# Hybrid layer: adaptive norm, convolution, block attention and squared-ReLU feed-forward

A Trainium2 kernel in Tile, and a series of changes to it. Each change is traced through the code, then its result is given.

The kernel records its instructions in an `Order` object, which plans a schedule and emits them, while dependencies between accesses of a tile and the slots of the pools order the engines. Each fp32 product of the feed-forward part is built in `mm3` from high and low `F32R` parts, with weights loaded by DMA, split on ScalarE and VectorE, and multiplied on TensorE. The feed-forward part uses a seven-product block scheme: `outcome` stores split activations and their sums to the `gd` tensors in DRAM, `load` fetches them, and `blocks` yields the matching weight sums to `seven`. The last block of the second half goes through `four`, which multiplies the plain operands in `quads`. Jobs queued in `waiting` gate each quarter of a row, add the residual and, except for the last quarter, write sums of squares to `ssum`, which `finish` reduces before it scales and stores the row.

## The inputs

The reference program's inputs, by name, type and shape:

~~~text
x: float32 [1, 512, 2048]
c: float32 [1, 2048]
w_ada: float32 [1, 2048, 12288]
b_ada: float32 [1, 12288]
norm1_g: float32 [1, 2048]
w_in: float32 [1, 2048, 5656]
conv_w: float32 [1, 3, 1024]
conv_b: float32 [1, 1024]
cmp_pe_k: float32 [1, 32, 128]
cmp_pe_v: float32 [1, 32, 128]
cmp_w1_k: float32 [1, 4096, 256]
cmp_w2_k: float32 [1, 256, 128]
cmp_w1_v: float32 [1, 4096, 256]
cmp_w2_v: float32 [1, 256, 128]
gnorm_conv_g: float32 [1, 1024]
gnorm_attn_g: float32 [1, 1024]
w_out: float32 [1, 2048, 2048]
norm2_g: float32 [1, 2048]
w_ff1: float32 [1, 2048, 8192]
w_ff2: float32 [1, 8192, 2048]
normf_g: float32 [2048]
~~~

## The kernel

This version passes the check below. Parts that the changes do not touch are left out, as marked.

~~~python
import math
from itertools import cycle
from contextlib import ExitStack
import concourse.bass as bass
import concourse.tile as tile
from concourse import mybir
from concourse._compat import with_exitstack
F32 = mybir.dt.float32
F32R = mybir.dt.float32r
BF16 = mybir.dt.bfloat16
AF = mybir.ActivationFunctionType
OP = mybir.AluOpType
AX = mybir.AxisListType
P = 128
T = 512
D = 2048
NK = D // P
HD = 128
NG = 2
NR = 4
NQ = T // P
NCMP = (T - 32) // 16 + 1
EPS = 1e-6
NEG = -1e30
SCALE = HD ** -0.5
BLOB = 1072
SLOT = 1024
NMAIN = 29
NSIDE = 7
NWA = 8
NBANK = 6
NLATE = 14
NATT = 3
NGATE = 6
NWARM = 3
SLACK = 4.0
MARGIN = 6.0
FAST = 378e3
V_BADA, V_N1, V_CW, V_CB, V_GC, V_GA, V_N2, V_C, V_ID, V_END = \
    0, 96, 112, 136, 144, 152, 160, 176, 192, 320
C_COS, C_SIN, C_MASK, C_CMASK, C_ROW, C_END = 0, 512, 1024, 1152, 1280, 1281
M_SH1, M_SC1, M_G1, M_SH2, M_SC2, M_G2 = range(6)
W_A, W_F, W_V, W_T = 64, 128, 134, 256
def weave(ap, m):
    names = " ".join("xyz"[:len(ap.shape) - 2])
    return ap.rearrange(f"p {names} (a b i) -> p {names} a i b", b=2, i=m)
def plainly(ap, m):
    names = " ".join("xyz"[:len(ap.shape) - 2])
    return ap.rearrange(f"p {names} (a i b) -> p {names} a i b", b=2, i=m)
def by_block(ap, pattern="p (r b i) -> p r i b"):
    return ap.rearrange(pattern, b=2, i=W_A)
class Order:
    RATE = 340e3
# ... lines 54 to 67 left out
        def __init__(self, order, name, real):
            self.order, self.name, self.real = order, name, real
        def __getattr__(self, op):
            def record(*args, **kw):
                self.order.record(self.name, op, getattr(self.real, op), args, kw)
            return record
    @staticmethod
    def extent(ap):
        pat = list(ap.ap)
        if ap.space == bass.MemoryType.DRAM:
            return ap.name, ap.offset, ap.offset + sum((n - 1) * abs(s) for s, n in pat)
        if ap.space == bass.MemoryType.PSUM:
            return ap.name, 0, T
        lo = ap.offset % pat[0][0] if pat[0][0] else ap.offset
        return ap.name, lo, lo + sum((n - 1) * abs(s) for s, n in pat[1:])
    @staticmethod
    def width(ap):
        n = 1
        for _, c in list(ap.ap)[1:]:
            n *= c
        return n
# ... lines 89 to 159 left out
    def keep(self, tile):
        self.kept.add(tile.name)
    def emit(self):
        nodes = self.nodes
        t, ideal, fixed, best = 0.0, {}, None, None
        for x in nodes:
            if x.eng == "tensor" and not x.loose:
                ideal[x.i] = t
                t += x.cost
            for i in x.preds:
                nodes[i].succs.append(x.i)
        for n in range(self.passes):
            total, out = self.plan(ideal, t, fixed)
            if best is None or total < best[0]:
                best = total, [(x.begin, x.i) for x in out]
            ideal = {x.i: x.begin for x in nodes if x.eng == "tensor" and not x.loose}
            t = total
            fixed = sorted(ideal, key=lambda i: (ideal[i], i)) if n % 2 == 0 else None
        self.total = best[0], sum(x.cost for x in nodes if x.eng == "tensor"), t
        for begin, i in best[1]:
            nodes[i].begin = begin
        prev = None
        for _, i in sorted(best[1]):
            ins = self.tc.keep_in_program_order(nodes[i].call())
            if nodes[i].born:
                if prev is not None:
                    self.tc.add_manual_dep(
                        ins.ins, prev.ins.name,
                        mybir.DependencyInfo(mybir.DependencyClass.NoSync, mybir.DependencyReason.DATA),
                        reason="slot order")
                prev = ins
# ... lines 191 to 277 left out
def hybrid_layer(ctx: ExitStack, tc: tile.TileContext, a, out):
    nc = tc.nc
    PSUM = bass.MemoryType.PSUM
    consts = ctx.enter_context(tc.tile_pool(name="consts", bufs=1))
    small = ctx.enter_context(tc.tile_pool(name="small", bufs=4))
    mainp = ctx.enter_context(tc.tile_pool(name="mainp", bufs=NMAIN))
    dram = ctx.enter_context(tc.tile_pool(name="dram", bufs=1, space=bass.MemoryType.DRAM))
    front = ExitStack()
    attc = front.enter_context(tc.tile_pool(name="attc", bufs=1))
    stage = front.enter_context(tc.tile_pool(name="stage", bufs=2))
    def slot(dtype=F32, name="m"):
        return mainp.tile([P, SLOT], dtype, name=name, tag="m")
    def pair(dtype=F32, name="m"):
        return slot(dtype, name)[:, :2 * T].rearrange("p (a b) -> p a b", a=2)
# ... lines 292 to 295 left out
    ts = [small.tile([P, T], F32, name="t", tag="t", bufs=5) for _ in range(5)]
    scr, temps = ts[0].bitcast(BF16), cycle(ts[1:])
    accums = cycle([small.tile([P, T], F32, name="sacc", tag="acc2k", bufs=2) for _ in range(2)])
    wraw = cycle([stage.tile([P, BLOB + 16], F32, name="raw", bufs=3) for _ in range(3)])
    whl = cycle([[stage.tile([P, BLOB + 16], F32R, name=n) for n in ("wh", "wl")] for _ in range(2)])
    accs = cycle([small.tile([P, 2], F32, name="acc") for _ in range(4)])
    def temp(shape=(P, T), dtype=F32, name=None):
        t = next(temps)[:, :math.prod(shape[1:])].bitcast(dtype)
        if len(shape) == 4:
            return t.rearrange("p (a b c) -> p a b c", b=shape[2], c=shape[3])
        return t if len(shape) == 2 else t.rearrange("p (a b) -> p a b", b=shape[2])
    def accum(name=None):
        return next(accums)
    class lane:
        def __init__(self, n):
            self.n = n
        def __enter__(self):
            self.n, order.lane = order.lane, self.n
        def __exit__(self, *_):
            order.lane = self.n
    class floating:
        def __enter__(self):
            order.loose = True
        def __exit__(self, *_):
            order.loose = False
    def weights(src, cols=1024, spare=False):
        raw = next(wraw)[:, :cols]
        nc.sync.dma_start(out=raw, in_=src)
        wh, wl = (slot(F32R, name="sw") for _ in range(2)) if spare else next(whl)
        wh, wl = wh[:, :cols], wl[:, :cols]
        nc.scalar.activation(wh, raw, AF.Copy)
        nc.vector.tensor_tensor(out=wl, in0=raw, in1=wh.bitcast(F32), op=OP.subtract)
        return wh, wl
    def split(dst, src):
        nc.scalar.activation(dst[:, 0], src, AF.Copy)
        nc.vector.tensor_tensor(out=dst[:, 1], in0=src, in1=dst[:, 0].bitcast(F32), op=OP.subtract)
    def mm3_low(ps, lh, ll, rh, rl, start, stop):
        nc.tensor.matmul(ps, lh, rl, start=start, stop=False)
        nc.tensor.matmul(ps, lh, rh, start=False, stop=False)
        nc.tensor.matmul(ps, ll, rh, start=False, stop=stop)
    def mm3(ps, lh, ll, rh, rl, start, stop, more=False, m=0):
        if m:
            ps, rh, rl = plainly(ps, m), weave(rh, m), weave(rl, m)
        nc.tensor.matmul(ps, lh, rh, start=start, stop=False, skip_group_check=more)
        nc.tensor.matmul(ps, lh, rl, start=False, stop=False, skip_group_check=more)
        nc.tensor.matmul(ps, ll, rh, start=False, stop=stop, skip_group_check=more)
    vec = consts.tile([P, V_END], F32, name="vec")
# ... lines 343 to 350 left out
    attc_cst = attc.tile([P, 320], F32, name="cst")
# ... lines 352 to 357 left out
    ones = consts.tile([P, P], F32, name="ones")
    nc.vector.memset(ones, 1.0)
    eps = consts.tile([P, 1], F32, name="eps")
    nc.vector.memset(eps, EPS)
    mod = consts.tile([P, 96], F32, name="mod")
    aff = consts.tile([P, 2 * NK], F32, name="aff")
    cs = [pair(name="cs") for _ in range(2)]
    sc = small.tile([P, NK], F32, name="sc", bufs=1)
# ... lines 366 to 370 left out
    nc.scalar.activation(small.tile([P, 1], F32, name="junk", bufs=1), th[:, 0:1], AF.Sqrt, scale=0.0, bias=eps)
# ... lines 372 to 375 left out
    def dot(w, i, acc, n, c=None, t=None):
        nc.vector.tensor_tensor_reduce(out=scr if t is None else t, in0=w,
                                       in1=(cs if c is None else c)[i].rearrange("p a b -> p (a b)"), scale=1.0,
                                       scalar=acc[:, 0:1] if i else vec[:, V_BADA + n:V_BADA + n + 1],
                                       op0=OP.mult, op1=OP.add,
                                       accum_out=mod[:, n:n + 1] if i else acc[:, 0:1])
# ... lines 382 to 391 left out
    def col(which, k):
        return mod[:, which * NK + k:which * NK + k + 1]
    def row_norm(bank, square, width, dst, t0=0, t1=NQ):
        total = bank()
        for t in range(t0, t1):
            nc.tensor.matmul(total[:, t:t + 1], square[:, t * P:(t + 1) * P], ones[:, 0:1],
                             start=True, stop=True)
        return row_bcast(bank, total[:, t0:t1], width, dst[:, t0 * P:t1 * P])
    def row_bcast(bank, total, width, dst):
        n = total.shape[-1]
        rs = small.tile([P, NQ], F32, name="rs", bufs=3)[:, :n]
# ... lines 403 to 408 left out
    def spread(bank, v):
        ps = bank()
        for n in range(v.shape[-1]):
            nc.tensor.matmul(ps[:, n * P:(n + 1) * P], v[:, n:n + 1].to_broadcast([P, P]), ident,
                             start=True, stop=True)
        return ps
    def modulate(x, k, which, sh):
        t = temp(name="tmod")[:, :x.shape[-1]]
        nc.scalar.activation(t, x, AF.Identity, scale=aff[:, which * NK + k:which * NK + k + 1],
                                 bias=col(sh, k))
        return t
    def scale_col(which, k, sc, g):
        nc.vector.scalar_tensor_tensor(out=aff[:, which * NK + k:which * NK + k + 1], in0=col(sc, k),
                                           scalar=1.0, in1=vec[:, g + k:g + k + 1], op0=OP.add, op1=OP.mult)
    proj = ExitStack()
    side = proj.enter_context(tc.tile_pool(name="side", bufs=NSIDE, reuse_waits="tile"))
    psp = proj.enter_context(tc.tile_pool(name="psp", bufs=8, space=PSUM))
    banks = cycle([psp.tile([P, T], F32, name="ps") for _ in range(8)])
    def bank():
        return next(banks)
# ... lines 429 to 431 left out
    def busy(x):
        nc.tensor.matmul(idle[:, :x.shape[-1]], ident, x, start=True, stop=True)
# ... lines 434 to 458 left out
    csd = [dram.tile([P, 2, T], F32, name=f"csd{i}") for i in range(2)]
# ... lines 460 to 465 left out
    def tokens(k, r):
        x = xs[k // 2][:, k % 2]
        if k < 3:
            nc.vector.scalar_tensor_tensor(out=x, in0=r, scalar=aff[:, k:k + 1], in1=x, op0=OP.mult, op1=OP.mult)
            h = side.tile([P, 2, T], F32R, name="h")
# ... lines 471 to 473 left out
        h = side.tile([P, 2, T], F32R, name="h") if k < NSIDE else pair(F32R, name="h_m")
# ... lines 475 to 477 left out
    def low(h, t, sh=None):
        if sh is None:
            nc.vector.tensor_tensor(out=h[:, 1], in0=t, in1=h[:, 0].bitcast(F32), op=OP.subtract)
        else:
            nc.vector.scalar_tensor_tensor(out=h[:, 1], in0=t, scalar=sh, in1=h[:, 0].bitcast(F32), op0=OP.add,
                                               op1=OP.subtract)
        hs.append(h)
# ... lines 485 to 507 left out
    kslc = [attc.tile([P, 2, 32 + T], F32R, name=f"kslc{g}") for g in range(NG)]
# ... lines 509 to 540 left out
    def blob(s):
        return weights(a[steps[s][0]][steps[s][1]])
# ... lines 543 to 549 left out
    nc.scalar.activation(small.tile([P, 1], F32, name="junk", bufs=1), eps, AF.Tanh)
# ... lines 551 to 618 left out
    def other():
        return next(others)
# ... lines 621 to 646 left out
    def tick():
        if background:
            try:
                with lane(-1):
                    next(background[0])
            except StopIteration:
                background.pop(0)
    def project(src, tiles):
        ps = bank()
        for half in range(2):
# ... lines 657 to 664 left out
    vcmp = attc.tile([P, NG, 2, P], F32R, name="vcmp")
# ... lines 666 to 668 left out
    attc.tile([P, 56], F32, name="fill")
# ... lines 670 to 775 left out
    gates = attc.tile([P, NQ, NG, NR, 3], F32, name="gates")
    vv, vps = {}, []
    def gate(g, t):
        return gates[:, t, g].rearrange("p r b -> p (r b)")
    def open_gate(g, t):
        nc.vector.tensor_scalar(gate(g, t), gate(g, t), 1.0, 0.5, op0=OP.add, op1=OP.mult)
    def hold(g, t, src):
        if t % 2 == 0:
            vps.append(pair(F32R, name="vv").rearrange("p h (t c) -> p h t c", t=2))
        vv[g, t] = vps[-1][:, :, t % 2]
        split(vv[g, t], src[:, :256])
    def values(g):
        pv = [both[i] for i in (4, 6, 7, 5)] if g else [bank() for _ in range(NQ)]
        for n, blk in enumerate(range(4) if g == 0 else (2, 3, 1, 0)):
# ... lines 790 to 799 left out
            if g == 0 and blk == 1:
                with floating():
                    row_norm(other, sacc, 1024, rc)
                    nc.scalar.activation(small.tile([P, 1], F32, name="junk", bufs=1), rc[:, 0:1], AF.Tanh)
# ... lines 804 to 815 left out
    def head(n):
        q = pair(F32R, name="q")
        for _ in rope_split(q, raws[n], SCALE):
            pass
        qs.append(q)
    def mixed(j):
        y = ys[j // 2][:, j % 2]
        nc.vector.scalar_tensor_tensor(out=y, in0=y, scalar=vec[:, V_GC + j:V_GC + j + 1], in1=rc,
                                       op0=OP.mult, op1=OP.mult)
        m = pair(F32R, name="mix")
        split(m, y)
        mix.append(m)
    def heads(g):
        for n in range(g * NR, g * NR + NR):
            head(n)
            yield
    def between():
        yield from heads(0)
        for j in range(8):
            mixed(j)
            if j % 2:
                yield
# ... lines 838 to 871 left out
    pa = att.enter_context(tc.tile_pool(name="pa", bufs=8, reuse_waits="tile"))
    pss = att.enter_context(tc.tile_pool(name="pss", bufs=3, space=PSUM, reuse_waits="tile"))
    psw = att.enter_context(tc.tile_pool(name="psw", bufs=2, space=PSUM, reuse_waits="tile"))
    psv = att.enter_context(tc.tile_pool(name="psv", bufs=1, space=PSUM, reuse_waits="tile"))
    pst = att.enter_context(tc.tile_pool(name="pst", bufs=2, space=PSUM, reuse_waits="tile"))
    ssq = attc.tile([P, NG, NQ], F32, name="ssq")
# ... lines 878 to 884 left out
    pws = cycle([psw.tile([P, T], F32, name="pw") for _ in range(2)])
    scores = cycle([pss.tile([P, T], F32, name="s") for _ in range(3)])
    turned = cycle([pst.tile([P, T], F32, name="pt") for _ in range(2)])
    pvs = cycle([psv.tile([P, T], F32, name="pv")])
    ps_ = cycle([pa.tile([P, T], F32, name="p") for _ in range(8)])
    tts = cycle([pa.tile([P, 2, T], F32R, name="tt", bufs=3) for _ in range(3)])
    pcs = cycle([attc.tile([P, NR + 3, 32], F32, name="pc", bufs=2) for _ in range(2)])
    srs = cycle([attc.tile([P, P], F32, name="sr")])
    cols4 = {n: cycle([small.tile([P, NR], F32, name=n) for _ in range(4)]) for n in ("nm", "sm", "cf")}
# ... lines 894 to 909 left out
    def attention(g, qb):
        L = (qb + 1) * P
# ... lines 912 to 1018 left out
    tot = small.tile([P, NQ], F32, name="tot", bufs=1)
# ... lines 1020 to 1043 left out
    ffp = ffn.enter_context(tc.tile_pool(name="ffp", bufs=2, reuse_waits="tile"))
    psf = ffn.enter_context(tc.tile_pool(name="psf", bufs=8, space=PSUM, reuse_waits="tile"))
    HT = T // 2
    rw = cycle([ffp.tile([P, 1024], F32, name="rw", bufs=6) for _ in range(6)])
    ffp.tile([P, 48], F32, name="skip", bufs=1)
    gt = cycle([ffp.tile([P, 2, 2, HT], F32R, name="gt", bufs=3) for _ in range(3)])
    raw12 = cycle([ffp.tile([P, 1024], F32, name="gt", bufs=3) for _ in range(3)])
    gb = cycle([ffp.tile([P, 2, HT], F32R, name="gb", bufs=1)])
    p1s = cycle([ffp.tile([P, HT], F32, name="p1", bufs=3) for _ in range(3)])
    sg = {t: cycle([ffp.tile([P, 1024], d, name="sg", bufs=2) for _ in range(2)])
          for t, d in (("first", F32R), ("sums", F32))}
    hl = cycle([ffp.tile([P, n], F32R, name=f"hl{n}", bufs=b) for n, b in ((2176, 2), (2128, 1))
                for _ in range(b)])
    banks = cycle([psf.tile([P, T], F32, name="pf") for _ in range(8)])
    LO, HI = slice(0, HT), slice(HT, T)
    halves = (LO, HI)
    whole = slice(0, T)
    def bankf():
        return next(banks)
    def raw_blob(src):
        raw = next(rw)
        nc.sync.dma_start(out=raw, in_=src)
        return raw
    def hl_tile(lo=0):
        t = next(hl)
        return t[:, lo:lo + 1024], t[:, lo + 1024:lo + 2048]
    def hl_split():
        t = next(hl)
        return [bass.AP(tensor=t.tensor, offset=t.offset + o, ap=[t.ap[0], [528, 2], [1, 512]]) for o in (0, 1088)]
    def columns(w, k):
        return w[:, k * P:(k + 1) * P] if len(w.shape) == 2 else w[:, k // 4, k % 4 * P:(k % 4 + 1) * P]
    def hilo(dst, src, minus=False):
        if len(dst[0].shape) == 3:
            src = src.rearrange("p (a b) -> p a b", a=2)
        if minus:
            nc.scalar.activation(dst[0], src, AF.Copy, scale=-1.0)
            nc.vector.scalar_tensor_tensor(out=dst[1], in0=src, scalar=-1.0, in1=dst[0].bitcast(F32),
                                           op0=OP.mult, op1=OP.subtract)
        else:
            nc.scalar.activation(dst[0], src, AF.Copy)
            nc.vector.tensor_tensor(out=dst[1], in0=src, in1=dst[0].bitcast(F32), op=OP.subtract)
        return dst
    def square_into(sacc, xm, c, first):
        def like(v):
            return v if len(xm.shape) == 2 else v.rearrange("p (c t) -> p c t", c=2)
# ... lines 1089 to 1104 left out
    x1d = [dram.tile([P, 2, 2, HT], F32, name=f"x1d{i}") for i in range(NK // 2)]
# ... lines 1106 to 1118 left out
    for i in range(8):
        if i < 3:
            dst = hl_tile() if i else hl_split()
        elif i == 3:
            dst = [next(sg["first"]) for _ in range(2)]
        elif i == 4:
            dst = [next(gt).rearrange("p a b c -> p (a b c)")
                   for _ in range(2)]
        else:
            dst = [slot(F32R, name="kw")[:, :1024] for _ in range(2)]
        kept.append(hilo(dst, raw_blob(a["w_oa2"][i])))
    def late_out(hf):
        ps = []
        for i in range(8):
            if i % 2 == 0:
                ps.append(bankf())
            wh, wl = kept[i]
            for k in range(8):
                mm3(ps[-1][:, halves[i % 2]], columns(wh, k), columns(wl, k), mixa[k][:, 0, halves[hf]],
                    mixa[k][:, 1, halves[hf]], k == 0, k == 7, m=W_F)
        for i in range(8):
            c = halves[hf]
            residual(ps[i // 2][:, halves[i % 2]], 8 + i, c)
            if i % 4 > 1:
                j = 4 + i // 4 * 2 + i % 2
                nc.gpsimd.dma_start(out=x1d[j][:, hf], in_=x1[j][:, hf])
    B1, U6, T5, B2, T7, B3, T4, G12 = range(8)
    r2 = accum("rc")
    tok = [[None] * 4 for _ in range(8)]
    def tslot():
        return slot(F32R, name="tk")[:, :4 * HT].rearrange("p (k h t) -> p k h t", k=2, h=2)
    def tsplit(dst, src):
        nc.scalar.activation(dst[:, :, 0], src, AF.Copy)
        nc.vector.tensor_tensor(out=dst[:, :, 1], in0=src, in1=dst[:, :, 0].bitcast(F32), op=OP.subtract)
    def sub(dst, x, y, op=OP.subtract):
        nc.vector.tensor_tensor(out=dst, in0=x, in1=y, op=op)
    def normed(i, hf):
        c = halves[hf]
        x = x1[i][:, hf]
        t = temp((P, 2, HT), name="xr")
        nc.vector.tensor_tensor(out=t, in0=x, in1=r2[:, None, c].to_broadcast([P, 2, HT]), op=OP.mult)
        for j in range(2):
            k = i // 2 * 4 + i % 2 + 2 * j
            nc.scalar.activation(x[:, j], t[:, j], AF.Identity, scale=aff[:, NK + k:NK + k + 1],
                                 bias=col(M_SH2, k))
    def half_norm(hf, dst):
        with floating():
            row_norm(bankf, sacc, D, dst, 2 * hf, 2 * hf + 2)
    def low_tokens():
        for i in range(8):
            normed(i, 0)
            b = (B1, B2)[i % 2]
            tok[b][i // 2] = tslot()
            tsplit(tok[b][i // 2], x1[i][:, 0])
    def high_tokens():
        for q in range(4):
            tok[T5][q], tok[B3][q] = tslot(), tslot()
            t5 = temp((P, 2, HT), name="t5")
            for u in range(2):
                normed(2 * q + u, 1)
            sub(t5, x1[2 * q][:, 1], x1[2 * q][:, 0])
            tsplit(tok[B3][q], x1[2 * q + 1][:, 1])
            tsplit(tok[T5][q], t5)
        for q in range(4):
            t7, u6, t4 = [temp((P, 2, HT), name="t") for _ in range(3)]
            x, y = x1[2 * q], x1[2 * q + 1]
            sub(t7, x[:, 1], y[:, 1])
            sub(u6, x[:, 0], t7)
            sub(t4, y[:, 0], u6)
            for i, t in ((T7, t7), (U6, u6), (T4, t4)):
                tok[i][q] = tslot()
                tsplit(tok[i][q], t)
    def plus(dst, x, src):
        if src is None:
            sub(dst, dst, x, OP.add)
        else:
            nc.gpsimd.dma_start(out=dst, in_=src, accum_op=OP.add)
    def operands(raw, minus=False, reset=False, have=None, add=None):
        a11, a21, a22, a12 = raw
        s1, s2 = [next(sg["sums"]) for _ in range(2)]
        sub(s1, a21, a22, OP.add)
        sub(s2, s1, a11, OP.add)
        yield hilo(hl_split() if reset else hl_tile(), a11)
        yield hilo(hl_tile(), s2)
        yield hilo(hl_tile(), s1, minus)
        yield hilo(hl_tile(), a12)
        plus(a21, a11, add and add[0])
        yield hilo(hl_tile(), a21)
        plus(s2, a12, add and add[1])
        yield hilo(hl_tile(), s2)
        yield have if have else hilo(hl_tile(), a22)
    def run(ps, w, toks, first, last, base=0, n=8, c=LO):
        wh, wl = w
        for k in range(n):
            t = toks[k // 2][:, k % 2]
            mm3(ps[:, c], columns(wh, base + k), columns(wl, base + k), t[:, 0], t[:, 1], first and k == 0, last and k == n - 1, True, W_F)
    CHAIN = {B1: ("a", True, False), U6: ("b", True, False), T5: ("c", True, False),
             B2: ("a", False, True), T7: ("b", False, False), B3: ("c", False, True),
             T4: ("b", False, True)}
    gd = [[[dram.tile([P, 2, 2, HT], F32R, name=f"g{f}_{i}_{j}") for j in range(2)] for i in range(8)]
          for f in range(8)]
    def outcome(p, x, y, zv):
        store = nc.sync if p >= 30 else nc.gpsimd
        z, v = zv
        sub(z[:, 0], x[:, 0], y[:, 1])
        sub(z[:, 1], y[:, 1], y[:, 0])
        sub(v[:, 0], z[:, 0], y[:, 0], OP.add)
        sub(v[:, 1], x[:, 1], v[:, 0])
        for src, idx in ((x, (B1, B2)), (z, (T5, T7)), (v, (U6, T4))):
            g = next(gt)
            tsplit(g, src)
            for j in range(2):
                store.dma_start(out=gd[p // 4][idx[j]][p % 4 // 2][:, p % 2].bitcast(F32), in_=g[:, j].bitcast(F32))
        for j, i in enumerate((B3, G12) if p >= 28 else (B3,)):
            g = temp((P, 2, HT), F32R, name="g12") if j else next(gb)
            split(g, y[:, j])
            store.dma_start(out=gd[p // 4][i][p % 4 // 2][:, p % 2].bitcast(F32), in_=g.bitcast(F32))
    def ff1(p):
        raw = [raw_blob(a["w_f1"][p, b]) for b in range(4)]
        ps = {}
        x, y = temp((P, 2, HT), name="gx"), temp((P, 2, HT), name="gy")
        for i, w in enumerate(operands(raw, True, p % 4 == 3, add=[a["w_f1"][p, b] for b in (0, 3)] if p < 29 else None)):
            ch, first, last = CHAIN[i]
            if first:
                ps[ch] = bankf()
            run(ps[ch], w, tok[i], first, True)
            b = ps[ch][:, :HT]
            if i == B1:
                p1 = next(p1s)
                nc.scalar.activation(p1, b, AF.Copy)
            elif i == U6:
                sub(y[:, 1], p1, b)
            elif i == T5:
                sub(y[:, 0], b, p1, OP.add)
            elif i == B2:
                nc.scalar.activation(x[:, 0], b, AF.Relu)
            elif i == T7:
                sub(y[:, 0], b, y[:, 0])
            elif i == B3:
                sub(y[:, 1], b, y[:, 1], OP.add)
                nc.scalar.activation(y, y, AF.Relu)
                nc.scalar.activation(y, y, AF.Square)
            elif i == T4:
                sub(x[:, 1], b, p1)
                nc.scalar.activation(x[:, 1], x[:, 1], AF.Relu)
        nc.scalar.activation(x, x, AF.Square)
        outcome(p, x, y, [temp((P, 2, HT), name="gz") for _ in range(2)])
    A11, A21, A22, A12 = range(4)
    NP = 2
    plan = [(p, b, i, u, 0, i == B1) for p in range(NP)
            for b, i, u in ((A11, B1, 0), (A21, B1, 1), (A12, B2, 0), (A22, B2, 1))]
    for p, blobs in ((1, (A21, A12, A22, A11)), (0, (A21, A22, A11, A12))):
        for n, b in enumerate(blobs):
            u = int(b in (A21, A22))
            plan.append((p, b, T5 if b in (A11, A21) else B3, u, 1,
                         all((c in (A21, A22)) != u for c in blobs[:n])))
    makes = {0: (5,), 2: (6,), 4: (7,), 8: (11,), 9: (14,), 10: (15,)}
    stay = {8: 5, 9: 6, 10: 7, 12: 1, 13: 3}
    made, results, firsts = {}, {}, {}
    spare = slot(name="snap")[:, :1024]
    gsums = [spare[:, j * HT:(j + 1) * HT] for j in (2, 3)]
    def make(n):
        p, b = plan[n][:2]
        if n == 1:
            dst = [next(sg["first"]) for _ in range(2)]
        elif n == 3:
            dst = [next(gt).rearrange("p a b c -> p (a b c)")
                   for _ in range(2)]
        else:
            dst = hl_tile() if n % 4 else hl_split()
        made[n] = hilo(dst, raw_blob(a["w_f1"][p, b]))
    def results_of(p):
        x, y, z, v = [temp((P, 2, HT)) for _ in range(4)]
        for u in range(2):
            nc.scalar.activation(x[:, u], results[p, u][:, LO], AF.Relu)
            sub(y[:, 1 - u], firsts[p, u], results[p, u][:, HI], OP.add)
        nc.scalar.activation(x, x, AF.Square)
        nc.scalar.activation(y, y, AF.Relu)
        nc.scalar.activation(y, y, AF.Square)
        outcome(p, x, y, (z, v))
    def gate_part(s):
        gsum, b = gsums[s // 8 % 2], s % 8
        order.margin = MARGIN
        nc.sync.dma_start(out=spare[:, :T], in_=a["w_gate"][s])
        order.margin = 0.0
        for j in range(2):
            w, c = spare[:, j * HT:(j + 1) * HT], sc[:, 2 * b + j:2 * b + j + 1]
            if b + j == 0:
                nc.vector.tensor_scalar(gsum, w, c, None, op0=OP.mult)
            else:
                nc.vector.scalar_tensor_tensor(out=gsum, in0=w, scalar=c, in1=gsum, op0=OP.mult, op1=OP.add)
    def gate_sum(n):
        total, gsum = bankf(), gsums[n % 2]
        m = M_G2 * NK + NK - NGATE + 2 * n
        for i in range(2):
            nc.tensor.matmul(total[:, i:i + 1], gsum[:, i * P:(i + 1) * P], ones[:, 0:1], start=True, stop=True)
        nc.vector.tensor_tensor(out=mod[:, m:m + 2], in0=total[:, :2], in1=vec[:, V_BADA + m:V_BADA + m + 2],
                                op=OP.add)
    def part(n):
        p, b, i, u, hf, first = plan[n]
        if hf == 0 and first:
            results[p, u] = bankf()
        run(results[p, u], made[stay.get(n, n)], tok[i], first, True, c=halves[hf])
        if i == B1:
            firsts[p, u] = spare[:, (2 * p + u) * HT:(2 * p + u + 1) * HT] if p < 2 \
                else next(p1s)
            nc.scalar.activation(firsts[p, u], results[p, u][:, LO], AF.Copy)
        for m in makes.get(n, ()):
            make(m)
# ... lines 1328 to 1343 left out
    for p in range(NP, 32):
# ... lines 1345 to 1347 left out
        for s in [s for s in range(4 * NGATE) if when[s] == p]:
            gate_part(s)
    xt = []
    base = [spare[:, j * T:(j + 1) * T] for j in range(2)]
    gdr = dram.tile([NK, P], F32, name="gdr")
    def part_of(h, t, U, u):
        return xt[4 * U + 2 * h + t][:, u * T:(u + 1) * T]
    def turned(ps, w, toks, t, c, first, last):
        for k in range(2):
            s = slice(k * T, (k + 1) * T)
            x = toks[c][:, k].rearrange("p h (i b) -> p h b i", b=2)[:, :, t]
            mm3(ps, x[:, 0], x[:, 1], w[0][:, s], w[1][:, s], first and k == 0, last and k == 1, True, W_T)
    def blocks(n):
        src = a["w_f2"][n]
        a11, a21, a22, s = [], [], [], []
        first = n < 2
        for c in range(2):
            for tiles, b in ((a21, 1), (a22, 2)):
                tiles.append(raw_blob(src[b, c]))
            s.append(next(sg["sums"]))
            sub(s[c], a21[c], a22[c], OP.add)
        for c in range(2):
            a11.append(raw_blob(src[0, c]))
        yield [hilo(hl_tile(), s[c]) for c in range(2)]
        for c in range(2):
            sub(s[c], s[c], a11[c], OP.add)
            plus(a21[c], a11[c], src[0, c] if n == 14 else None)
        yield [hilo(hl_tile(), s[c]) for c in range(2)]
        a12 = [slot(name="a12")[:, :1024] if first else next(raw12) for _ in range(2)]
        for c in range(2):
            nc.sync.dma_start(out=a12[c], in_=src[3, c])
        for c in range(2):
            plus(s[c], a12[c], None if first else src[3, c])
        for x in (a11, a21, a12, a22, s):
            yield [hilo(hl_tile(), x[c]) for c in range(2)]
    CHAIN = ((T5, "c", True), (U6, "b", True), (B1, "a", True), (T7, "b", False), (B2, "a", False),
             (T4, "b", False), (B3, "c", False))
    GOES = {U6: (1, 0, True, True), T5: (1, 1, True, True), B2: (0, 0, False, True), T7: (1, 1, False, False),
            B3: (1, 0, False, False), T4: (0, 1, False, True)}
    fb = [bankf() for _ in range(8)]
    turns = cycle(fb[6:])
    def seven(f, U):
        n = 2 * f + U
        ps = {"cba"[i] if n % 2 == 0 else "abc"[i]: fb[2 * i:2 * i + 2] for i in range(3)}
        for (i, ch, first), ws in zip(CHAIN, blocks(n)):
            some(1)
            for c, w in enumerate(ws):
                for t in range(2):
                    turned(ps[ch][t], w, tok[i], t, c, first and c == 0, c == 1)
            for t in range(2):
                b = ps[ch][t]
                if i == B1:
                    x = base[2 * U + t]
                    if f == 0:
                        nc.scalar.activation(x, b, AF.Copy)
                    else:
                        sub(x, b, x, OP.add)
                    continue
                h, u, neg, new = GOES[i]
                x = part_of(h, t, U, u)
                if new and f == 0:
                    nc.scalar.activation(x, b, AF.Copy, scale=-1.0 if neg else 1.0)
                else:
                    sub(x, x, b, OP.subtract if neg else OP.add)
    def add_base(U):
        for t in range(2):
            b = base[2 * U + t]
            for h, u, neg in ((1, 0, False), (1, 1, True), (0, 1, True)):
                x = part_of(h, t, U, u)
                sub(x, x, b, OP.subtract if neg else OP.add)
    def residual_of(h, t, U, u, xr):
        ps = next(turns)
        for i in range(4):
            nc.tensor.transpose(ps[:, i * P:(i + 1) * P], xr[i % 2][:, h, i // 2, t * P:(t + 1) * P], ident)
        return ps
    resd = dram.tile([2 * NQ, 2, P, T], F32, name="resd")
    def turn_residual(U, u):
        xr = residuals(U, u)
        for h, t in pieces:
            def job(h=h, t=t):
                r = temp(name="res")
                nc.scalar.activation(r, residual_of(h, t, U, u, xr), AF.Copy)
                nc.sync.dma_start(out=resd[4 * U + 2 * h + t, u], in_=r)
            waiting.append(job)
    def gated(x, h, t, U, u):
        sub(x, x, gate[U][:, u * T:(u + 1) * T], OP.mult)
        nc.gpsimd.dma_start(out=x, in_=resd[4 * U + 2 * h + t, u], accum_op=OP.add)
    def squares(x, h, t, n):
        nc.scalar.activation(temp(name="sq")[:, :x.shape[-1]], x, AF.Square, accum_out=ssum[2 * h + t][:, n:n + 1])
    pieces = [(h, t) for h in range(2) for t in range(2)]
    def residuals(U, u):
        xr = [slot(name="xr")[:, :1024].rearrange("p (c j t) -> p c j t", c=2, j=2) for _ in range(2)]
        for j in range(2):
            nc.sync.dma_start(out=xr[j], in_=x1d[4 * U + 2 * u + j])
        return xr
    def gate_later(U, u, last=False):
        for h, t in pieces:
            def job(h=h, t=t):
                x = part_of(h, t, U, u)
                gated(x, h, t, U, u)
                if not last:
                    squares(x, h, t, 2 * U + u)
                if (U, u) == (0, 1):
                    sub(xt[2 * h + t], xt[2 * h + t], normg[0], OP.mult)
            waiting.append(job)
    def some(n):
        for _ in range(min(n, len(waiting))):
            waiting.pop(0)()
    def four(U, u):
        src = a["w_f2"][14 + U]
        jobs = [(k, b, c) for k, b in enumerate((1, 2) if u else (0, 3)) for c in range(2)]
        if u == 0:
            ps = [next(outs) for _ in pieces]
            for k, b, c in jobs:
                w = hilo(hl_tile(), raw_blob(src[b, c]))
                for n, (h, t) in enumerate(pieces):
                    turned(ps[n], w, quads[h][k], t, c, k == c == 0, k == c == 1)
                some(2)
            for n, (h, t) in enumerate(pieces):
                x = part_of(h, t, U, u)
                sub(x, x, ps[n], OP.add)
            gate_later(U, u)
            return
        held = [hl_tile() for _ in range(3)] + [[slot(F32R, name="hw")[:, :1024] for _ in range(2)]]
        ws = [hilo(dst, raw_blob(src[b, c])) for dst, (_, b, c) in zip(held, jobs)]
        for h, t in pieces:
            ps = next(outs)
            for w, (k, b, c) in zip(ws, jobs):
                turned(ps, w, quads[h][k], t, c, k == c == 0, k == c == 1)
            some(2)
            step = HT if (h, t) == pieces[-1] else T
            for n in range(T // step):
                c = slice(n * step, (n + 1) * step)
                x, y = part_of(h, t, U, u)[:, c], temp(name="gb")[:, :step]
                sub(y, ps[:, c], gate[U][:, u * T:(u + 1) * T][:, c], OP.mult)
                sub(x, x, y, OP.add)
                squares(x, h, t, 3 + n)
            finish(h, t, 3 + T // step)
    def finish(h, t, n):
        i = 2 * h + t
        rs = small.tile([P, NQ], F32, name="rs", bufs=3)[:, :1]
        nc.vector.tensor_reduce(out=rs, in_=ssum[i][:, :n], axis=AX.X, op=OP.add)
        nc.scalar.activation(rs, rs, AF.Sqrt, scale=1.0 / D, bias=eps)
        nc.vector.reciprocal(rs, rs)
        x = xt[4 + i]
        for c in (slice(T, 2 * T), slice(0, T)) if i == 3 else (slice(0, 2 * T),):
            nc.vector.scalar_tensor_tensor(out=x[:, c], in0=x[:, c], scalar=rs[:, 0:1], in1=normg[1][:, c], op0=OP.mult,
                                           op1=OP.mult)
            nc.sync.dma_start(out=out[i][:, 1024 + c.start:1024 + c.stop], in_=x[:, c])
        x = xt[i]
        nc.scalar.activation(x, x, AF.Copy, scale=rs[:, 0:1])
        (nc.scalar if i == 3 else nc.gpsimd).dma_start(out=out[i][:, :1024], in_=x)
    def load(f, i):
        for j in range(2):
            tok[i][j] = tslot()
            nc.sync.dma_start(out=tok[i][j].bitcast(F32), in_=gd[f][i][j].bitcast(F32))
    waiting = []
    for f in range(7):
        for i, _, _ in CHAIN:
            load(f, i)
        if 2 <= f <= 5:
            turn_residual((f - 2) // 2, f % 2)
        for U in range(2):
            if f == 0:
                xt += [slot(name="xt")[:, :1024] for _ in range(4)]
                if U:
                    base += [next(temps) for _ in range(2)]
                    temps = cycle([next(temps) for _ in range(3)])
            seven(f, U)
        if f == 1:
            nc.sync.dma_start(out=gdr.rearrange("k p -> p k"), in_=mod[:, M_G2 * NK:])
    for i, _, _ in CHAIN:
        load(7, i)
    def over_tokens(src, name):
        tiles = []
        for U in range(2):
            tiles.append(slot(name=name)[:, :1024])
            nc.sync.dma_start(out=tiles[-1], in_=bass.AP(tensor=src.tensor, offset=src.offset + U * 1024, ap=[[0, P], [1, 1024]]))
        return tiles
    gate = over_tokens(gdr, "gate")
    ssum = [small.tile([P, 8], F32, name="ssum", bufs=4) for _ in range(4)]
    add_base(1)
    gate_later(1, 1, True)
    seven(7, 0)
    load(7, G12)
    quads = [[tok[B1], tok[B2]], [tok[G12], tok[B3]]]
    outs = cycle(fb[6:] + fb[2:6])
    normg = over_tokens(a["normf"], "normg")
    add_base(0)
    for u in range(2):
        gate_later(0, u)
    for u in range(2):
        four(1, u)
    order.emit()
    ffn.close()
def _stored(np, m):
    return np.arange(2 * m).reshape(m, 2).T.reshape(-1)
def _in_turn(np, m):
    return np.arange(2 * m).reshape(2, m).T.reshape(-1)
def _shape_constants(np):
# ... lines 1548 to 1557 left out
    n = np.arange(32)
    for b in range(NQ):
        ok = (16 * n[None, :] + 31 <= b * P + i[:, None]) & (n[None, :] < NCMP)
        cst[:, C_CMASK + b * 32:C_CMASK + (b + 1) * 32] = np.where(ok, 0.0, NEG)
    cst[:, C_ROW] = i >= 31
    return cst
def _layouts(np, x, c, w_ada, b_ada, norm1_g, w_in, conv_w, conv_b, cmp_pe_k, cmp_pe_v, cmp_w1_k,
             cmp_w2_k, cmp_w1_v, cmp_w2_v, gnorm_conv_g, gnorm_attn_g, w_out, norm2_g, w_ff1, w_ff2,
             normf_g):
    def tiles(w):
        k, n = w.shape
        h = k // 1024
        return w.reshape(h, 8, P, n // P, P).transpose(3, 0, 2, 1, 4).reshape(h * n // P, P, 1024)
    def cols(v):
        return v.reshape(-1, P).T
    def quads(w):
        w = w.reshape(-1, 2, 2, P, 1024)
        return np.stack([w[:, 0, 0], w[:, 1, 0], w[:, 1, 1], w[:, 0, 1]], axis=1)
    w_in = w_in[0]
    d = {"cst": _shape_constants(np)}
    xt = x[0].T.reshape(NK // 2, 2, P, T).transpose(0, 2, 1, 3)
    d["xt"] = xt.reshape(NK // 2, P, 2, T // P, P)[..., _stored(np, W_A)].reshape(xt.shape)
    d["xr"] = xt.reshape(NK // 2, P, 2, 2, T // 2)[..., _in_turn(np, W_F)].reshape(xt.shape)
    early = D * 6 - P * NGATE
    d["w_ada"] = w_ada[0][:, :early].T.reshape(-1, P, 2, 1024).transpose(0, 2, 1, 3).reshape(-1, P, 1024)
# ... lines 1583 to 1589 left out
    d["w_cv"] = conv[:, :1024].reshape(NK, P, 1024)
    d["w_conv"] = tiles(conv[:, 1024:])
    d["w_q"] = w_in[:, 3072:4096].reshape(8, 2, P, 2, 512).transpose(3, 0, 2, 1, 4).reshape(16, P, 1024)
    wv = [np.concatenate([w_in[:, 4864 + P * g:4864 + P * g + P], w_in[:, 5376 + P * g:5376 + P * g + P],
# ... lines 1594 to 1596 left out
    d["cmp_w1"] = np.concatenate([w[0][..., _stored(np, W_F)].reshape(8, 4, P, 256).transpose(0, 2, 1, 3).reshape(8, P, 1024)
                                  for w in (cmp_w1_k, cmp_w1_v)])
    d["w_oc"] = tiles(w_out[0][:1024])
    d["w_oa"] = w_out[0][1024:, :1024].reshape(8, P, 1024)
    d["w_oa2"] = tiles(w_out[0][1024:, 1024:])
    d["w_f1"] = quads(w_ff1[0].reshape(8, 2, P, 32, 2, P).transpose(3, 4, 1, 2, 0, 5))
    f2 = w_ff2[0].reshape(8, 2, 2, 2, P, 2, 2, T)[..., _stored(np, W_T)].transpose(0, 5, 6, 3, 1, 4, 2, 7)
    f2 = f2.reshape(16, 2, 2, 2, P, 1024)
    d["w_f2"] = np.stack([f2[:, 0, 0], f2[:, 1, 0], f2[:, 1, 1], f2[:, 0, 1]], axis=1)
    d["normf"] = normf_g.reshape(2, 1024)
    return d
OUT_SHAPE = (NQ, P, D)
def unpack(out):
    import numpy as np
    once = _in_turn(np, W_F)
    full = np.empty((2, T // 2, D), out.dtype)
    full[:, once] = out.reshape(2, T // 2, D)
    return full.reshape(1, T, D)
def kernel(**inputs):
# ... lines 1616 to 1621 left out
    args = {k[3:]: nc.dram_tensor(k, v.shape, mybir.dt.from_np(v.dtype), kind="ExternalInput").ap()
            for k, v in arrays.items()}
    out = nc.dram_tensor("out", OUT_SHAPE, F32, kind="ExternalOutput").ap()
# ... lines 1625 to 1629 left out
~~~

## The check

Each version is built for the chip and then run in the instruction-level simulator with its race detector on. The run must end, and the outputs must be finite and agree with the reference within bounds. A version can fail by a data race (a PSUM bank conflict among them), a semaphore race, a deadlock, NaN or inf, wrong values, a read of memory that it has not written, or a refusal by the build. The simulator fills memory that was never written with NaN and refuses most reads of bytes that still belong to an earlier tile. Tile gives a tile its slot at its first write; tiles of one tag take their slots in the order in which the code first writes them, while other ready work may be reordered; a deadlock over slots is found when the kernel is built.

## Change 1, to the kernel above

~~~diff
--- before.py
+++ after.py
@@ -1516,8 +1516,11 @@
             seven(f, U)
         if f == 1:
             nc.sync.dma_start(out=gdr.rearrange("k p -> p k"), in_=mod[:, M_G2 * NK:])
-    for i, _, _ in CHAIN:
-        load(7, i)
+    quads = [[None] * 2 for _ in range(2)]
+    for i, (h, k) in ((B1, (0, 0)), (B2, (0, 1)), (G12, (1, 0)), (B3, (1, 1))):
+        quads[h][k] = [tslot() for _ in range(2)]
+        for j in range(2):
+            nc.sync.dma_start(out=quads[h][k][j].bitcast(F32), in_=gd[7][i][j].bitcast(F32))
     def over_tokens(src, name):
         tiles = []
         for U in range(2):
@@ -1525,19 +1528,17 @@
             nc.sync.dma_start(out=tiles[-1], in_=bass.AP(tensor=src.tensor, offset=src.offset + U * 1024, ap=[[0, P], [1, 1024]]))
         return tiles
     gate = over_tokens(gdr, "gate")
+    normg = over_tokens(a["normf"], "normg")
     ssum = [small.tile([P, 8], F32, name="ssum", bufs=4) for _ in range(4)]
-    add_base(1)
+    last8 = [bankf() for _ in range(8)]
+    outs, turns = cycle(last8[:6]), cycle(last8[6:])
+    waiting = []
+    for U in (1, 0):
+        add_base(U)
     gate_later(1, 1, True)
-    seven(7, 0)
-    load(7, G12)
-    quads = [[tok[B1], tok[B2]], [tok[G12], tok[B3]]]
-    outs = cycle(fb[6:] + fb[2:6])
-    normg = over_tokens(a["normf"], "normg")
-    add_base(0)
-    for u in range(2):
-        gate_later(0, u)
-    for u in range(2):
-        four(1, u)
+    for U in range(2):
+        for u in range(2):
+            four(U, u)
     order.emit()
     ffn.close()
 def _stored(np, m):
~~~

The change drops `seven(7, 0)` and the seven-product loads of the last block, loads only the four `quads` operands, and calls `four(U, u)` for both halves. Two things are to be checked: whether each `finish` reduces only written `ssum` columns after every quarter of its row is complete, and whether `last8` takes over banks whose sums from `fb` have all been read.

`finish` reduces `ssum[i][:, :n]`. Columns 0, 1 and 2 come from the `gate_later` jobs of (0, 0), (0, 1) and (1, 0), through `squares(x, h, t, 2 * U + u)`; column 3 comes from the second branch of `four`. Only `u` guards that branch, so the new loop enters it at `four(0, 1)`. By then `four(0, 0)` has run the four (1, 1) jobs and queued its own four. At piece (0, 0) `some(2)` runs two of those, so column 0 of `ssum[0]` is written, and `squares` writes column 3. `finish(0, 0, 4)` then reads columns 1 and 2, which hold nothing: `gate_later(0, 1)` is never called, and `gate_later(1, 0)` comes later, in `four(1, 0)`.

The same `finish` also scales and stores rows whose other half is incomplete. That only gives wrong values, and its reduction comes first.

`bankf` cycles over eight tiles and `seven` never calls it, so `last8` names the tiles of `fb`. `seven` reads every sum `b` right after its products, and the write-after-read dependency orders the new matmuls. The banks hold.

Verdict: it reads memory that it has not written, or goes out of bounds.

Result: the version read memory that it had not written, or went out of bounds.

~~~text
RuntimeError: Attempt to read data for sbuf tensor ssum_5878 (id: 441) accessed memory that's partially uninitialized
~~~

## Change 2, to the kernel above

~~~diff
--- before.py
+++ after.py
@@ -1371,13 +1371,13 @@
         yield [hilo(hl_tile(), s[c]) for c in range(2)]
         for c in range(2):
             sub(s[c], s[c], a11[c], OP.add)
-            plus(a21[c], a11[c], src[0, c] if n == 14 else None)
+            plus(a21[c], None, src[0, c])
         yield [hilo(hl_tile(), s[c]) for c in range(2)]
-        a12 = [slot(name="a12")[:, :1024] if first else next(raw12) for _ in range(2)]
+        for c in range(2):
+            plus(s[c], None, src[3, c])
+        a12 = [next(raw12) for _ in range(2)]
         for c in range(2):
             nc.sync.dma_start(out=a12[c], in_=src[3, c])
-        for c in range(2):
-            plus(s[c], a12[c], None if first else src[3, c])
         for x in (a11, a21, a12, a22, s):
             yield [hilo(hl_tile(), x[c]) for c in range(2)]
     CHAIN = ((T5, "c", True), (U6, "b", True), (B1, "a", True), (T7, "b", False), (B2, "a", False),
~~~

The change makes both `plus` additions in `blocks` accumulating DMAs from `w_f2` for every `n`, and always takes `a12` from `raw12`. Two things are to be checked: whether the first writes of `raw12` can obtain the three slots it shares with `gt`, and whether each accumulation into `s` follows the `hilo` that reads the earlier sum and precedes the one that needs the new.

`raw12` has three tiles named `gt` with `bufs=3`, so they need the slots of the `gt` cycle. From `xt = []` to `order.emit()` nothing calls `next(gt)`; the last accesses of those tiles are stores in `outcome`, earlier in the code. These read what `tsplit` wrote and wait for nothing in `blocks`, so the three slots come free: `blocks(0)` claims two and `blocks(1)` the third. Later loads reuse the same tiles behind the `hilo` reads.

`s[c]` is read by the second yield's `hilo`, on ScalarE and VectorE. `plus(s[c], None, src[3, c])` stands after that yield and before the loop that ends with `s`. The DMA reads and writes `s[c]`, so the tracked dependencies make it wait for both reads and make the last `hilo` wait for its completion, the wait that the Trainium skill's "DMA: Bandwidth & Descriptors" requires around an accumulate. For `a21[c]` the earlier reader is the `sub` into `s[c]`, and its `hilo` follows in the final loop. `src[0, c]` and `src[3, c]` are what `a11` and `a12` load, so the sums keep their values.

Verdict: it passes the check.

Result: the version passed the check.

## Change 3, on top of change 2

~~~diff
--- before.py
+++ after.py
@@ -1360,14 +1360,11 @@
     def blocks(n):
         src = a["w_f2"][n]
         a11, a21, a22, s = [], [], [], []
-        first = n < 2
         for c in range(2):
-            for tiles, b in ((a21, 1), (a22, 2)):
+            for tiles, b in ((a21, 1), (a22, 2), (a11, 0)):
                 tiles.append(raw_blob(src[b, c]))
             s.append(next(sg["sums"]))
             sub(s[c], a21[c], a22[c], OP.add)
-        for c in range(2):
-            a11.append(raw_blob(src[0, c]))
         yield [hilo(hl_tile(), s[c]) for c in range(2)]
         for c in range(2):
             sub(s[c], s[c], a11[c], OP.add)
@@ -1384,13 +1381,11 @@
              (T4, "b", False), (B3, "c", False))
     GOES = {U6: (1, 0, True, True), T5: (1, 1, True, True), B2: (0, 0, False, True), T7: (1, 1, False, False),
             B3: (1, 0, False, False), T4: (0, 1, False, True)}
-    fb = [bankf() for _ in range(8)]
-    turns = cycle(fb[6:])
     def seven(f, U):
-        n = 2 * f + U
-        ps = {"cba"[i] if n % 2 == 0 else "abc"[i]: fb[2 * i:2 * i + 2] for i in range(3)}
-        for (i, ch, first), ws in zip(CHAIN, blocks(n)):
-            some(1)
+        ps = {}
+        for (i, ch, first), ws in zip(CHAIN, blocks(2 * f + U)):
+            if first:
+                ps[ch] = [bankf() for _ in range(2)]
             for c, w in enumerate(ws):
                 for t in range(2):
                     turned(ps[ch][t], w, tok[i], t, c, first and c == 0, c == 1)
@@ -1420,18 +1415,9 @@
         for i in range(4):
             nc.tensor.transpose(ps[:, i * P:(i + 1) * P], xr[i % 2][:, h, i // 2, t * P:(t + 1) * P], ident)
         return ps
-    resd = dram.tile([2 * NQ, 2, P, T], F32, name="resd")
-    def turn_residual(U, u):
-        xr = residuals(U, u)
-        for h, t in pieces:
-            def job(h=h, t=t):
-                r = temp(name="res")
-                nc.scalar.activation(r, residual_of(h, t, U, u, xr), AF.Copy)
-                nc.sync.dma_start(out=resd[4 * U + 2 * h + t, u], in_=r)
-            waiting.append(job)
-    def gated(x, h, t, U, u):
+    def gated(x, h, t, U, u, xr):
         sub(x, x, gate[U][:, u * T:(u + 1) * T], OP.mult)
-        nc.gpsimd.dma_start(out=x, in_=resd[4 * U + 2 * h + t, u], accum_op=OP.add)
+        sub(x, x, residual_of(h, t, U, u, xr), OP.add)
     def squares(x, h, t, n):
         nc.scalar.activation(temp(name="sq")[:, :x.shape[-1]], x, AF.Square, accum_out=ssum[2 * h + t][:, n:n + 1])
     pieces = [(h, t) for h in range(2) for t in range(2)]
@@ -1441,14 +1427,13 @@
             nc.sync.dma_start(out=xr[j], in_=x1d[4 * U + 2 * u + j])
         return xr
     def gate_later(U, u, last=False):
+        xr = residuals(U, u)
         for h, t in pieces:
             def job(h=h, t=t):
                 x = part_of(h, t, U, u)
-                gated(x, h, t, U, u)
+                gated(x, h, t, U, u, xr)
                 if not last:
                     squares(x, h, t, 2 * U + u)
-                if (U, u) == (0, 1):
-                    sub(xt[2 * h + t], xt[2 * h + t], normg[0], OP.mult)
             waiting.append(job)
     def some(n):
         for _ in range(min(n, len(waiting))):
@@ -1468,13 +1453,15 @@
                 sub(x, x, ps[n], OP.add)
             gate_later(U, u)
             return
+        for i in range(4):
+            waiting.append(lambda x=xt[i]: sub(x, x, normg[0], OP.mult))
         held = [hl_tile() for _ in range(3)] + [[slot(F32R, name="hw")[:, :1024] for _ in range(2)]]
         ws = [hilo(dst, raw_blob(src[b, c])) for dst, (_, b, c) in zip(held, jobs)]
         for h, t in pieces:
             ps = next(outs)
             for w, (k, b, c) in zip(ws, jobs):
                 turned(ps, w, quads[h][k], t, c, k == c == 0, k == c == 1)
-            some(2)
+            some(len(waiting) if h == t == 1 else 3)
             step = HT if (h, t) == pieces[-1] else T
             for n in range(T // step):
                 c = slice(n * step, (n + 1) * step)
@@ -1490,23 +1477,22 @@
         nc.scalar.activation(rs, rs, AF.Sqrt, scale=1.0 / D, bias=eps)
         nc.vector.reciprocal(rs, rs)
         x = xt[4 + i]
-        for c in (slice(T, 2 * T), slice(0, T)) if i == 3 else (slice(0, 2 * T),):
-            nc.vector.scalar_tensor_tensor(out=x[:, c], in0=x[:, c], scalar=rs[:, 0:1], in1=normg[1][:, c], op0=OP.mult,
-                                           op1=OP.mult)
-            nc.sync.dma_start(out=out[i][:, 1024 + c.start:1024 + c.stop], in_=x[:, c])
+        for u in (1, 0):
+            y, g = x[:, u * T:(u + 1) * T], normg[1][:, u * T:(u + 1) * T]
+            nc.vector.scalar_tensor_tensor(out=y, in0=y, scalar=rs[:, 0:1], in1=g, op0=OP.mult, op1=OP.mult)
+            if i == 3 or u == 0:
+                y = y if i == 3 else x
+                nc.sync.dma_start(out=out[i][:, 1024 + (u if i == 3 else 0) * T:2048 if u or i < 3 else 1024 + T], in_=y)
         x = xt[i]
         nc.scalar.activation(x, x, AF.Copy, scale=rs[:, 0:1])
-        (nc.scalar if i == 3 else nc.gpsimd).dma_start(out=out[i][:, :1024], in_=x)
+        nc.scalar.dma_start(out=out[i][:, :1024], in_=x)
     def load(f, i):
         for j in range(2):
             tok[i][j] = tslot()
             nc.sync.dma_start(out=tok[i][j].bitcast(F32), in_=gd[f][i][j].bitcast(F32))
-    waiting = []
     for f in range(7):
         for i, _, _ in CHAIN:
             load(f, i)
-        if 2 <= f <= 5:
-            turn_residual((f - 2) // 2, f % 2)
         for U in range(2):
             if f == 0:
                 xt += [slot(name="xt")[:, :1024] for _ in range(4)]
@@ -1525,17 +1511,19 @@
             nc.sync.dma_start(out=tiles[-1], in_=bass.AP(tensor=src.tensor, offset=src.offset + U * 1024, ap=[[0, P], [1, 1024]]))
         return tiles
     gate = over_tokens(gdr, "gate")
+    normg = over_tokens(a["normf"], "normg")
     ssum = [small.tile([P, 8], F32, name="ssum", bufs=4) for _ in range(4)]
     add_base(1)
-    gate_later(1, 1, True)
     seven(7, 0)
     load(7, G12)
     quads = [[tok[B1], tok[B2]], [tok[G12], tok[B3]]]
-    outs = cycle(fb[6:] + fb[2:6])
-    normg = over_tokens(a["normf"], "normg")
     add_base(0)
+    last8 = [bankf() for _ in range(8)]
+    outs, turns = cycle(last8[:6]), cycle(last8[6:])
+    waiting = []
     for u in range(2):
         gate_later(0, u)
+    gate_later(1, 1, True)
     for u in range(2):
         four(1, u)
     order.emit()
~~~

The change takes the banks of `seven` from `bankf`, transposes residuals at the end instead of through `resd`, and requeues the gating and `normg[0]` jobs. Two things are to be checked: whether `mainp` has slots for the `xr` tiles beside `quads`, `gate`, `normg` and `xt`, and whether `waiting` has run every job a piece depends on before `finish` handles that piece.

`mainp` has 29 slots. After `seven(7, 0)` the tiles that may still be read are eight of `xt`, `spare`, two of `gate`, two of `normg` and eight of `quads`: 21. The `xr` pairs of (0, 0), (0, 1) and (1, 1) make 27. The eight jobs run in `four(1, 0)` free two pairs, which leaves room for the pair of (1, 0) and the two `hw` tiles. The slots suffice.

`waiting` holds twelve jobs when `four(1, 0)` starts, four each of (0, 0), (0, 1) and (1, 1), and four `some(2)` calls run the first eight. `gate_later(1, 0)` queues its four behind those of (1, 1), and `four(1, 1)` appends four `normg[0]` jobs. At piece (0, 0) `some(3)` runs three (1, 1) jobs. `squares` writes column 3, and `finish(0, 0, 4)` reduces columns 0 to 3 of `ssum[0]`. Column 2 belongs to the fifth job, so it is read unwritten.

The `normg[0]` job of `xt[0]` is ninth, after `xt[0]` is stored. That second fault only gives wrong values; the reduction precedes it.

Verdict: it reads memory that it has not written, or goes out of bounds.

Result: the version read memory that it had not written, or went out of bounds.

~~~text
RuntimeError: Attempt to read data for sbuf tensor ssum_5871 (id: 435) accessed memory that's partially uninitialized
~~~

## Change 4, to the kernel above

~~~diff
--- before.py
+++ after.py
@@ -1229,10 +1229,9 @@
             tsplit(g, src)
             for j in range(2):
                 store.dma_start(out=gd[p // 4][idx[j]][p % 4 // 2][:, p % 2].bitcast(F32), in_=g[:, j].bitcast(F32))
-        for j, i in enumerate((B3, G12) if p >= 28 else (B3,)):
-            g = temp((P, 2, HT), F32R, name="g12") if j else next(gb)
-            split(g, y[:, j])
-            store.dma_start(out=gd[p // 4][i][p % 4 // 2][:, p % 2].bitcast(F32), in_=g.bitcast(F32))
+        g = next(gb)
+        split(g, y[:, 0])
+        store.dma_start(out=gd[p // 4][B3][p % 4 // 2][:, p % 2].bitcast(F32), in_=g.bitcast(F32))
     def ff1(p):
         raw = [raw_blob(a["w_f1"][p, b]) for b in range(4)]
         ps = {}
@@ -1371,7 +1370,7 @@
         yield [hilo(hl_tile(), s[c]) for c in range(2)]
         for c in range(2):
             sub(s[c], s[c], a11[c], OP.add)
-            plus(a21[c], a11[c], src[0, c] if n == 14 else None)
+            plus(a21[c], a11[c], None if first else src[0, c])
         yield [hilo(hl_tile(), s[c]) for c in range(2)]
         a12 = [slot(name="a12")[:, :1024] if first else next(raw12) for _ in range(2)]
         for c in range(2):
~~~

The change makes `outcome` store only the `B3` half of `y` for every `p`, and makes `blocks` add `a11` into `a21` by accumulating DMA for all but the first two `n`. Two things are to be checked: whether every `gd` tensor that `load` reads has been written, and whether the accumulation into `a21` is ordered between its last earlier reader and its `hilo`.

`outcome` fills the `gd` tensors, which have eight indices per block. After the diff its stores cover `B1` and `B2` from `x`, `T5` and `T7` from `z`, `U6` and `T4` from `v`, and `B3` from `y[:, 0]`: seven indices. `y[:, 1]`, which went to `G12` for `p >= 28`, is no longer split or stored. The loop over `CHAIN` loads exactly those seven for block 7. After `seven(7, 0)`, however, `load(7, G12)` still copies `gd[7][G12][0]` and `gd[7][G12][1]`, and `G12` is index 7. Both tensors are wholly unwritten, so the DMA reads NaN for `tok[G12]`, which is `quads[1][0]`, an operand of `four` for `h = 1`.

The accumulation into `a21[c]` comes after `sub(s[c], a21[c], a22[c], OP.add)`, its last earlier reader, and before the `hilo` of `a21[c]` in the closing loop of `blocks`. The DMA reads and writes the tile, so tracked dependencies hold it between the two. This place is in order; the missing `G12` store decides.

Verdict: it produces NaN or inf.

Result: the version produced NaN or inf.

~~~text
NonfiniteError: g7_7_0_5713 has 131072 nan elements, 100%
~~~

## Change 5, to the kernel above

~~~diff
--- before.py
+++ after.py
@@ -1219,6 +1219,13 @@
           for f in range(8)]
     def outcome(p, x, y, zv):
         store = nc.sync if p >= 30 else nc.gpsimd
+        if p >= 28:
+            for src, idx in ((x, (B1, B2)), (y, (B3, G12))):
+                g = next(gt)
+                tsplit(g, src)
+                for j in range(2):
+                    store.dma_start(out=gd[7][idx[j]][p % 4 // 2][:, p % 2].bitcast(F32), in_=g[:, j].bitcast(F32))
+            return
         z, v = zv
         sub(z[:, 0], x[:, 0], y[:, 1])
         sub(z[:, 1], y[:, 1], y[:, 0])
@@ -1229,10 +1236,9 @@
             tsplit(g, src)
             for j in range(2):
                 store.dma_start(out=gd[p // 4][idx[j]][p % 4 // 2][:, p % 2].bitcast(F32), in_=g[:, j].bitcast(F32))
-        for j, i in enumerate((B3, G12) if p >= 28 else (B3,)):
-            g = temp((P, 2, HT), F32R, name="g12") if j else next(gb)
-            split(g, y[:, j])
-            store.dma_start(out=gd[p // 4][i][p % 4 // 2][:, p % 2].bitcast(F32), in_=g.bitcast(F32))
+        g = next(gb)
+        split(g, y[:, 0])
+        store.dma_start(out=gd[p // 4][B3][p % 4 // 2][:, p % 2].bitcast(F32), in_=g.bitcast(F32))
     def ff1(p):
         raw = [raw_blob(a["w_f1"][p, b]) for b in range(4)]
         ps = {}
~~~

The change gives `outcome` an early path for `p >= 28` that stores only `x` and `y`, as `B1`, `B2`, `B3` and `G12`, and returns. Two things are to be checked: whether the halves of `y` split through `gt` land in the `gd[7]` tensors their readers expect, and whether every `gd[7]` tensor read by `load(7, i)` is written.

`tsplit(g, src)` writes the high part of both halves to `g[:, :, 0]` and the low part to `g[:, :, 1]`, so `g[:, j]` holds high and low of half `j`. With `idx` equal to `(B3, G12)`, `y[:, 0]` goes to `B3` and `y[:, 1]` to `G12`, each at `[p % 4 // 2][:, p % 2]`. That is the layout `split` produced, and p = 28 to 31 fill both tensors of each index. The halves of `y` land where `load` expects them.

For `p >= 28` the early path stores `B1`, `B2`, `B3` and `G12` and returns. The stores of `z` and `v` lie below the `return`, and for smaller `p` the block `p // 4` is at most 6. So `T5`, `T7`, `U6` and `T4` of block 7, eight tensors, receive nothing. The loop `load(7, i)` over `CHAIN` is unchanged and begins with `(T5, "c", True)`: in code order its first DMA reads `gd[7][T5][0]`, index 2, wholly unwritten. `seven(7, 0)` is still called and would multiply that NaN.

Verdict: it produces NaN or inf.

Result: the version produced NaN or inf.

~~~text
NonfiniteError: g7_2_0_5703 has 131072 nan elements, 100%
~~~
